# A change to a kernel

A Trainium2 kernel in raw Bass. Each change is traced through the code before it is run; then its result is given, and at the end why.

## The inputs

From the reference program:

~~~python
D_MODEL = 1024
BATCH = 1
SEQ = 1024
DEPTH = 2
DEC_BATCH = 8
DEC_SEQ = 4
PAST_LEN = 1024
PAGE_SIZE = 128
N_MIXERS = 2
N_SWA_LAYERS = (DEPTH + 1) // 2
N_MLA_LAYERS = DEPTH // 2
SWA_HEADS = 16
SWA_KV_HEADS = 4
SWA_GROUP = SWA_HEADS // SWA_KV_HEADS
SWA_HEAD_DIM = 64
WINDOW = 128
SWA_BLOCK = WINDOW
MLA_HEADS = 16
MLA_Q_LORA = 384
MLA_KV_LORA = 256
MLA_NOPE = 64
MLA_ROPE = 32
MLA_V = 64
MLA_Q_BLOCK = 128
ROPE_THETA = 10000.0
N_GROUPS = 8
EXPERTS_PER_GROUP = 8
N_EXPERTS = N_GROUPS * EXPERTS_PER_GROUP
TOP_K = 2
D_EXPERT = 256
MOE_BLOCK = 128
RMS_EPS = 1e-6
NEG_INF = -1e30
kernel_name = 'hybrid_swa_mla_hmoe_step'
~~~

The reference program's inputs, by name, type and shape:

~~~text
x_prompt: float32 [1, 1024, 1024]
x_sample: float32 [8, 4, 1024]
cache_swa_k: float32 [1, 8, 128, 4, 64]
cache_swa_v: float32 [1, 8, 128, 4, 64]
cache_mla_latent: float32 [1, 80, 128, 256]
cache_mla_krope: float32 [1, 80, 128, 32]
page_table: int32 [8, 8]
norm_attn: float32 [2, 1024]
norm_ffn: float32 [2, 1024]
norm_final: float32 [1024]
swa_w_qkv: float32 [1, 1024, 1536]
swa_b_qkv: float32 [1, 1536]
swa_sinks: float32 [1, 16]
swa_w_o: float32 [1, 1024, 1024]
swa_b_o: float32 [1, 1024]
mla_w_dqkv: float32 [1, 1024, 672]
mla_norm_q: float32 [1, 384]
mla_norm_kv: float32 [1, 256]
mla_w_uq: float32 [1, 384, 1536]
mla_w_uk: float32 [1, 256, 16, 64]
mla_w_uv: float32 [1, 256, 16, 64]
mla_w_o: float32 [1, 1024, 1024]
moe_w_group: float32 [2, 1024, 8]
moe_b_group: float32 [2, 8]
moe_w_expert: float32 [2, 1024, 64]
moe_b_expert: float32 [2, 64]
moe_w_gate: float32 [2, 64, 1024, 256]
moe_w_up: float32 [2, 64, 1024, 256]
moe_w_down: float32 [2, 64, 256, 1024]
~~~

## The kernel

This version passes the check below. Parts that the changes do not touch are left out, as marked.

~~~python
from contextlib import ExitStack
import numpy as np
import concourse.bass as bass
from concourse import mybir
F32 = mybir.dt.float32
I32 = mybir.dt.int32
ACT = mybir.ActivationFunctionType
ALU = mybir.AluOpType
AX = mybir.AxisListType
P = 128
D = 1024
SEQ = 1024
NB = 8
NT = 4
NS = NB * NT
PT = SEQ // P
TILES = PT + 1
ROWS = TILES * P
KC = D // P
HEADS = 16
KVH = 4
GRP = HEADS // KVH
HD = 64
WIN = 128
QKV = (HEADS + 2 * KVH) * HD
KVW = KVH * HD
# ... lines 27 to 37 left out
DE = 256
HALF = P // 2
EPAIRS = NE // 2
# ... lines 41 to 48 left out
def shape_constants():
# ... lines 50 to 56 left out
    sb = np.zeros((P, WIN + NT))
# ... lines 58 to 62 left out
    owner = np.zeros((P, HEADS))
# ... lines 64 to 75 left out
    rope = np.stack([np.cos(ang), np.sin(ang)], axis=2)
# ... lines 77 to 80 left out
    return {
# ... lines 82 to 84 left out
        "c_swa_dist": f(np.stack([swap(first), later, swap(later)], axis=1)),
        "c_swa_sample_bias": f(sb),
        "c_swa_owner": f(owner),
# ... lines 88 to 103 left out
def wait_if(eng, sem, n):
    if not isinstance(n, int) or n > 0:
        eng.wait_ge(sem, n)
def wait_apart(eng, sem, n, passed):
    eng.wait_ge(sem, n)
    eng.sem_inc(passed, 1)
class Chain:
    def __init__(self, eng, sem, per_tile=0):
        self.eng, self.sem, self.per_tile, self.base, self.n = eng, sem, per_tile, 0, 0
    def tile(self, t):
        self.base, self.n = t * self.per_tile, 0
    def link(self, ins):
        self.n += 1
        ins.then_inc(self.sem, 1)
        self.eng.wait_ge(self.sem, self.base + self.n)
# ... lines 119 to 122 left out
class Phase:
    def __init__(self, nc, stack, tag):
        self.nc, self.stack, self.tag, self.taken = nc, stack, tag, []
        stack.callback(self.release)
# ... lines 127 to 130 left out
    def sb(self, name, shape, dt=F32):
        return self.stack.enter_context(self.nc.sbuf_tensor(self.tag + name, shape, dt))
    def ps(self, name, shape, dt=F32):
        return self.stack.enter_context(self.nc.psum_tensor(self.tag + name, shape, dt))
    def sem(self, name):
        self.taken.append(self.nc.alloc_semaphore(self.tag + name))
        return self.taken[-1]
    def sems(self, name, n):
        return [self.sem(f"{name}{i}") for i in range(n)]
def swa_attention_phase(nc, io, dram, cst, space, outer):
    ident = cst["ident"]
    oT_all = space["oT"]
    PAIRS = HEADS // 2
    NU = PAIRS * PT
    with ExitStack() as stack:
        c = Phase(nc, stack, "a_")
        gain = c.sb("gain", [P, D])
        bias = c.sb("bias", [P, QKV])
        sink = c.sb("sink", [P, HEADS])
        nsink = c.sb("nsink", [P, HEADS])
        q = c.sb("q", [P, D])
        klast = c.sb("klast", [P, 2, KVW])
        v = c.sb("v", [P, 3, KVW])
        kc = c.sb("kc", [P, NB, KVW])
        vc = c.sb("vc", [P, NB, KVW])
        sbias = c.sb("sbias", [P, WIN + NT])
        owner = c.sb("owner", [P, HEADS])
        cache_in = c.sem("cache_in")
        ps_t = c.ps("ps_t", [P, 512])
        ps_q = c.ps("ps_q", [P, 512])
        ps_s = c.ps("ps_s", [P, 2, 2, 512])
        ps_p = c.ps("ps_p", [P, 4, P])
# ... lines 163 to 177 stand in the diff
            p = c.sb("p", [P, 2, 2, 2 * WIN])
            pT = c.sb("pT", [P, 2, 2, 2, 2, P])
# ... lines 180 to 186 stand in the diff
            x_in = c.sems("x_in", 2)
            sq_done, ms_done, rms_done, rstd_done, step_done, h_done = (c.sem(n) for n in (
                "sq_done", "ms_done", "rms_done", "rstd_done", "step_done", "h_done"))
            t_made, t_done = c.sem("t_made"), c.sem("t_done")
            qkv_made, q_done, kv_done, klast_done = c.sem("qkv_made"), c.sem("q_done"), c.sem("kv_done"), c.sem("klast_done")
            s_made, s_done, p_done = c.sem("s_made"), c.sem("s_done"), c.sem("p_done")
            pT_made, pT_done, o_made, o_done = (c.sem(n) for n in ("pT_made", "pT_done", "o_made", "o_done"))
            es_in, es_done, rden_done = c.sem("es_in"), c.sem("es_done"), c.sem("rden_done")
            chain, kv_out = c.sem("chain"), c.sem("kv_out")
            block = inner.enter_context(nc.Block(no_gpsimd_drain=True))
            rounds = {}
            order = [("h0", 0), ("h1", 0), ("k", 0), ("q0", 0), ("h0", 1), ("h1", 1)]
            for t in range(PT):
                order += [("r1", t - 1)] if t else []
                order += [("q1", t)] + ([("k", t + 1)] if t + 1 < PT else []) + [("r0", t)] + ([("q0", t + 1)] if t + 1 < PT else [])
                order += [("h0", t + 2), ("h1", t + 2)] if t + 2 <= PT else []
            order += [("r1", PT - 1)]
            for n, key in enumerate(order):
                rounds[key] = n
            @block.sync
            def _(eng):
# ... lines 208 to 211 left out
                for n in (2, 0, 1):
                    for k in range(0, KC, 2):
                        cols = slice(512 * n, 512 * n + 512)
                        eng.dma_start(w[:, k:k + 2, cols], wv[:, k:k + 2, cols]).then_inc(w_in[n], 16)
# ... lines 216 to 220 left out
                y = dram["expert_rows"].rearrange("(t k) d -> t k d", k=2)
                eng.wait_ge(zeroed, 1)
                for k in range(2):
                    eng.dma_start(y[SEQ + NS:ROWS, k], zeros[0:P - NS, :]).then_inc(stored, 16)
                eng.dma_start(dram["x0"][NS:P, :], zeros[0:P - NS, :]).then_inc(stored, 16)
                eng.dma_start(dram["x0"][0:NS, :], io["x_sample"].rearrange("b t d -> (b t) d")).then_inc(stored, 16)
                for t in range(2, TILES):
                    if t == 4:
                        eng.dma_start(kc[:], io["cache_swa_k"][0].rearrange("b w g d -> w b (g d)")).then_inc(cache_in, 16)
                        eng.dma_start(vc[:], io["cache_swa_v"][0].rearrange("b w g d -> w b (g d)")).then_inc(cache_in, 16)
                        eng.dma_start(sbias[:], io["c_swa_sample_bias"]).then_inc(cache_in, 16)
                        eng.dma_start(owner[:], io["c_swa_owner"]).then_inc(cache_in, 16)
                    eng.wait_ge(h_done, t - 1)
# ... lines 234 to 239 stand in the diff
                eng.dma_start(io["o_swa_v_prompt"][0, 0].rearrange("w g d -> w (g d)"), v[:, (PT - 1) % 3, :]).then_inc(kv_out, 16)
                eng.wait_ge(kv_out, 32)
                eng.wait_ge(const_in, 16 * len(others))
            @block.gpsimd
            def _(eng):
                eng.memset(cst["ones"][:], 1.0).then_inc(first_done, 1)
                eng.memset(kT[:, 2], 0.0).then_inc(first_done, 1)
                eng.memset(v[:, 2, :], 0.0).then_inc(first_done, 1)
                eng.memset(zeros[:], 0.0).then_inc(zeroed, 1)
                steps = 0
                def step(ins):
# ... lines 251 to 270 left out
            def _(eng):
                eng.dma_start(gain[:], io["norm_attn"][0:1, :].partition_broadcast(P)).then_inc(gain_in, 16)
                eng.dma_start(bias[:], io["swa_b_qkv"].partition_broadcast(P)).then_inc(small_in, 16)
                eng.dma_start(sink[:], io["swa_sinks"].partition_broadcast(P)).then_inc(small_in, 16)
# ... lines 275 to 277 left out
                def norm(t):
# ... lines 279 to 283 left out
                    eng.activation(junk[:], x[:, sl, :], ACT.Square, accum_out=ss[:, sl, :]).then_inc(sq_done, 1)
# ... lines 285 to 287 left out
                def turned(key, t):
                    eng.wait_ge(t_made, rounds[key, t] + 1)
                    src = ps_t[:].rearrange("p (c j) -> p c j", c=4)
# ... lines 291 to 310 left out
                def pT_out(m):
# ... lines 312 to 314 left out
                    eng.copy(pT[:, (m // 2) % 2, m % 2].rearrange("p s b j -> p (s b) j"), ps_p[:]).then_inc(pT_done, 1)
# ... lines 316 to 321 left out
                turned("h1", 0)
# ... lines 323 to 356 left out
            def _(eng):
                ch = Chain(eng, chain)
                def norm(t):
# ... lines 360 to 367 left out
                    if t:
                        eng.wait_ge(t_made, rounds["h1", t - 1] + 1)
                    eng.scalar_tensor_tensor(out=h[:], in0=x[:, sl, :], scalar=rstd[:, sl, :],
                                             in1=gain[:], op0=ALU.mult, op1=ALU.mult).then_inc(h_done, 1)
                def q_out(t, n):
                    eng.wait_ge(qkv_made, 3 * t + n + 2)
                    if t:
                        eng.wait_ge(t_made, rounds[f"q{n}", t - 1] + 1)
                    eng.scalar_tensor_tensor(out=q[:, 512 * n:512 * n + 512], in0=ps_q[:], scalar=HD ** -0.5,
                                             in1=bias[:, 512 * n:512 * n + 512], op0=ALU.mult, op1=ALU.add).then_inc(q_done, 1)
                def kv_parts(t):
                    eng.wait_ge(qkv_made, 3 * t + 1)
                    if t:
                        eng.wait_ge(t_made, rounds["k", t - 1] + 1)
# ... lines 382 to 384 left out
                    if t == PT - 1:
                        eng.tensor_tensor(klast[:, 0, :], ps_q[:, 0:KVW], bias[:, D:D + KVW], ALU.add).then_inc(klast_done, 1)
                    eng.tensor_tensor(v[:, t % 3, :], ps_q[:, KVW:], bias[:, D + KVW:], ALU.add).then_inc(kv_done, 1)
                    eng.tensor_tensor(kdup[:], k4(ps_q[:, 0:KVW]), k4(bias[:, D:D + KVW]), ALU.add).then_inc(kv_done, 1)
                def sample_out():
                    eng.wait_ge(qkv_made, 3 * PT + 1)
                    eng.wait_ge(t_made, rounds["q1", PT - 1] + 1)
# ... lines 392 to 394 left out
                    eng.tensor_tensor(klast[0:NS, 1, :], ps_q[2 * NS:3 * NS, 0:KVW], bias[0:NS, D:D + KVW], ALU.add).then_inc(klast_done, 1)
                    eng.wait_ge(o_made, 4 * (PT - 2))
                    eng.tensor_tensor(v[0:NS, PT % 3, :], ps_q[2 * NS:3 * NS, KVW:], bias[0:NS, D + KVW:], ALU.add).then_inc(kv_done, 1)
                def recips(t, half):
# ... lines 399 to 403 left out
                    if t:
                        eng.wait_ge(t_made, rounds[f"r{half}", t - 1] + 1)
                    eng.tensor_copy(rdw[:, half], tmp[:, a:a + 8].unsqueeze(2).to_broadcast([P, 8, HD])).then_inc(rden_done, 1)
                def rows_out(t, half):
                    eng.wait_ge(t_done, rounds[f"r{half}", t] + 1)
                    eng.wait_ge(o_made, 4 * t + 2 * half + 2)
                    eng.tensor_tensor(oT_all[:, 4 * half:4 * half + 4, P * t:P * t + P], ps_o[:], rdB[:, half], ALU.mult).then_inc(o_done, 1)
# ... lines 411 to 419 left out
                for m in range(NU):
# ... lines 421 to 425 left out
                    for j in range(2):
                        eng.scalar_tensor_tensor(out=s[:, u, j, :], in0=dist[:, kind, :], scalar=SLOPES[2 * i + j],
                                                 in1=ps_s[:, u, j, 0:2 * WIN], op0=ALU.mult, op1=ALU.add).then_inc(chain, 1)
# ... lines 429 to 459 left out
            def _(eng):
                def h_turn(t, half):
# ... lines 462 to 466 left out
                    ins.then_inc(t_made, 1)
                def q_turn(t, half):
# ... lines 469 to 474 left out
                    ins.then_inc(t_made, 1)
                def k_turn(t):
                    eng.wait_ge(kv_done, 2 * t + 2)
                    eng.wait_ge(t_done, rounds["k", t])
                    for g in range(KVH):
                        ins = eng.transpose(ps_t[:, P * g:P * g + P], kdup[:, g].rearrange("p a d -> p (a d)"), ident[:])
                    ins.then_inc(t_made, 1)
                def r_turn(t, half):
                    eng.wait_ge(rden_done, 2 * t + half + 1)
                    eng.wait_ge(t_done, rounds[f"r{half}", t])
                    for k in range(4):
                        ins = eng.transpose(ps_t[:, P * k:P * k + P], rdw[:, half, 2 * k:2 * k + 2].rearrange("p s d -> p (s d)"), ident[:])
                    ins.then_inc(t_made, 1)
                def project(t, step):
                    n, k = (2, 0, 1)[step // KC], step % KC
                    if k == 0:
                        eng.wait_ge(t_done, rounds["h1", t] + 1)
# ... lines 492 to 501 left out
                    ins = eng.matmul(ps_q[:], hT[:, t % 2, k, :], w[:, k, 512 * n:512 * n + 512], start=k == 0, stop=k == KC - 1)
                    if k == KC - 1:
                        ins.then_inc(qkv_made, 1)
                def project_sample(k):
                    if k == 0:
                        eng.wait_ge(t_done, rounds["h1", PT] + 1)
                        eng.wait_ge(q_done, 2 * PT)
                    for n in range(3):
                        ins = eng.matmul(ps_q[NS * n:NS * n + NS, :], hT[:, PT % 2, k, 0:NS], w[:, k, 512 * n:512 * n + 512],
# ... lines 511 to 513 left out
                def scores(m):
                    t, i = m // PAIRS, m % PAIRS
                    if i == 0:
                        eng.wait_ge(t_done, rounds["q0", t] + 1)
                    if i == 4:
                        eng.wait_ge(t_done, rounds["q1", t] + 1)
                    wait_if(eng, s_done, m - 1)
                    which = slice(0, 3, 2) if t % 3 == 0 else slice(t % 3 - 1, t % 3 + 1)
                    for j in range(2):
                        a = HD * j
                        ins = eng.matmul(ps_s[:, m % 2, j, 0:2 * WIN], qT[a:a + HD, t % 2, i, :], kT[a:a + HD, which, i // 2, :],
                                         start=True, stop=True)
                    ins.then_inc(s_made, 1)
                def turn(m):
                    eng.wait_ge(p_done, 2 * m + 2)
                    wait_if(eng, pT_done, m)
                    for j in range(2):
                        for b in range(2):
                            ins = eng.transpose(ps_p[:, 2 * j + b, :], p[:, m % 2, j, WIN * b:WIN * b + WIN], ident[:])
                    ins.then_inc(pT_made, 1)
                def values(n):
                    t, g = n // KVH, n % KVH
# ... lines 536 to 540 left out
                    for b, which in enumerate((low, high)):
                        for j in range(2):
                            ins = eng.matmul(ps_o[HD * j:HD * j + HD, 2 * (g % 2):2 * (g % 2) + 2, :], v[:, which, HD * g:HD * g + HD],
# ... lines 544 to 562 left out
                for t in range(PT):
                    step = 0
                    for i in range(PAIRS):
# ... lines 566 to 577 left out
                                project_sample(step)
                            step += 1
                        if i % 2 == 0 and m:
                            values(m // 2 - 1)
                        if i == 3 and t + 1 < PT:
                            k_turn(t + 1)
                        if i == 4:
                            r_turn(t, 0)
                        if i == 5 and t + 1 < PT:
                            q_turn(t + 1, 0)
                        if i >= 6 and t + 2 <= PT:
                            h_turn(t + 2, i - 6)
# ... lines 590 to 597 stand in the diff
    with ExitStack() as inner:
        c = Phase(nc, inner, "b_")
        vn = c.sb("vn", [NT, NB, KVW])
        sinkr = c.sb("sinkr", [P, 1])
        picked = c.sb("picked", [P, HEADS])
        qs = c.sb("qs", [P, NB, 2, 32])
        kT = c.sb("kT", [P, NB, 2, NK])
        s = c.sb("s", [P, NB, NK])
        nm, den, es, rden = (c.sb(n, [P, NB]) for n in ("nm", "den", "es", "rden"))
# ... lines 607 to 613 stand in the diff
        flat = ps_o[:].rearrange("p a j -> p (a j)")
        banks = [ps_s[:, n // 2, n % 2, :] for n in range(4)]
        rows = [banks[3 - half][:, 0:KVW].rearrange("p (b w) -> p b w", b=4) for half in range(2)]
        def rows_out(copy, odd):
            for j in range(2):
                for cc in range(2):
                    src = ps_p[HD * odd:HD * odd + HD].rearrange("p b (g r) -> p g b r", g=KVH)[:, :, :, 2 * NT * cc + NT * j:2 * NT * cc + NT * j + NT]
                    dst = oT_all[HD * j:HD * j + HD, cc::2, SEQ:SEQ + NS].rearrange("p g (b o t) -> p o g b t", o=2, t=NT)[:, odd]
                    copy(dst, src).then_inc(copied, 1)
        block = inner.enter_context(nc.Block(no_gpsimd_drain=True))
        @block.sync
        def _(eng):
            for b in range(NB):
                eng.dma_start(vn[:, b, :], v[NT * b:NT * b + NT, PT % 3, :]).then_inc(vn_in, 16)
            made = (("k", "cache_swa_k", klast[:, 1, :]), ("v", "cache_swa_v", v[:, PT % 3, :]))
            dst = {name: io[f"o_swa_{name}_sample"][0].rearrange("b w g d -> b w (g d)") for name, _, _ in made}
# ... lines 630 to 639 stand in the diff
            eng.wait_ge(wo_in, 16 * KC)
        @block.scalar
        def _(eng):
            for n in range(4):
                eng.wait_ge(kT_made, n + 1)
                eng.copy(kT[:, 2 * n:2 * n + 2, :, 0:WIN], banks[n].rearrange("p (b g w) -> p b g w", b=2, g=2)).then_inc(kT_done, 1)
            for b in range(NB):
                eng.wait_ge(nm_done, b // 3 + 1)
                eng.activation(s[:, b, :], s[:, b, :], ACT.Exp, bias=nm[:, b:b + 1], accum_out=den[:, b:b + 1]).then_inc(p_done, 1)
            eng.activation(es[:], es[:], ACT.Exp).then_inc(es_done, 1)
            eng.wait_ge(oT_made, 1)
            rows_out(eng.copy, 1)
        @block.vector
        def _(eng):
# ... lines 654 to 656 left out
            for g in range(KVH):
                r = slice(HD * (g % 2), HD * (g % 2) + HD)
                src = flat[0:HD, NS * GRP * g:NS * GRP * (g + 1)].rearrange("p (j b t) -> p b j t", j=GRP, b=NB)
                eng.tensor_copy(qs[r, :, g // 2, 0:GRP * NT].rearrange("p b (j t) -> p b j t", j=GRP), src).then_inc(q_done, 1)
            eng.wait_ge(q_made, 2)
            for g in range(KVH):
                r = slice(HD * (g % 2), HD * (g % 2) + HD)
                src = ps_p[0:HD, 0, NS * g:NS * g + NS].rearrange("p (b t) -> p b t", b=NB)
                eng.tensor_copy(kT[r, :, g // 2, WIN:], src).then_inc(kn_done, 1)
            ch.link(eng.tensor_tensor(picked[:], sink[:], owner[:], ALU.mult))
            ch.link(eng.tensor_reduce(sinkr[:], picked[:], AX.X, ALU.add))
            for n in range(3):
                nb = min(3, NB - 3 * n)
                at = slice(3 * n, 3 * n + nb)
# ... lines 671 to 677 left out
            ch.link(eng.memset(oT_all[:, :, SEQ + NS:], 0.0))
            for half in range(2):
                eng.wait_ge(pT_made, half + 1)
                eng.tensor_copy(pT[:, 4 * half:4 * half + 4].rearrange("p b r -> p (b r)"),
                                (ps_t[:] if half else ps_p[:].rearrange("p a j -> p (a j)"))).then_inc(pT_done, 1)
                eng.tensor_copy(pnT[:, 4 * half:4 * half + 4].rearrange("p b r -> p (b r)"), (flat if half else ps_q[:])[0:NT]).then_inc(pT_done, 1)
# ... lines 684 to 686 left out
            for half in range(2):
                at = slice(4 * half, 4 * half + 4)
                eng.wait_ge(o_made, half + 1)
                eng.tensor_tensor(o[:, at, :], rows[half], rden[:, at].unsqueeze(2).to_broadcast([P, 4, HD]), ALU.mult).then_inc(o_done, 1)
# ... lines 691 to 693 left out
        def _(eng):
            def keep_busy(n):
                for _ in range(n):
                    eng.transpose(ps_t[:, 0:P], ident[:], ident[:])
            def o_turn(n):
                eng.wait_ge(o_done, n // 2 + 1)
                return eng.transpose(ps_p[:, n, :], o[:, 2 * n:2 * n + 2, :].rearrange("p b d -> p (b d)"), ident[:])
            for h in range(HEADS):
                ins = eng.transpose(flat[0:HD, NS * h:NS * h + NS], q[0:NS, HD * h:HD * h + HD], ident[0:NS, 0:NS])
            ins.then_inc(q_made, 1)
            for g in range(KVH):
                ins = eng.transpose(ps_p[0:HD, 0, NS * g:NS * g + NS], klast[0:NS, 1, HD * g:HD * g + HD], ident[0:NS, 0:NS])
            ins.then_inc(q_made, 1)
            eng.wait_ge(cache_in, 64)
            for n in range(4):
                for i in range(4):
                    ins = eng.transpose(banks[n][:, P * i:P * i + P], kc[:, 2 * n + i // 2, P * (i % 2):P * (i % 2) + P], ident[:])
                ins.then_inc(kT_made, 1)
            eng.wait_ge(q_done, KVH)
            eng.wait_ge(kn_done, KVH)
            for b in range(NB):
# ... lines 715 to 717 left out
                for g in range(KVH):
                    r = slice(HD * (g % 2), HD * (g % 2) + HD)
# ... lines 720 to 730 left out
            eng.wait_ge(vn_in, 16 * NB)
# ... lines 732 to 744 left out
def tail_phase(nc, io, dram, cst, layer, space, lg, gates):
# ... lines 746 to 748 left out
    oT_all, xr, w_o, misc = space["oT"], space["xr"], space["w_o"], space["misc"]
# ... lines 750 to 752 left out
    b_out, junk = misc[:, 2 * D:3 * D], misc[:, 3 * D:4 * D]
    b_o = io["swa_b_o"]
    with ExitStack() as stack:
# ... lines 756 to 789 left out
        cols = c.sb("cols", [P, 2, EPAIRS])
# ... lines 791 to 806 left out
        norm_in, wr_in, b_r_in, wiped = c.sem("norm_in"), c.sem("wr_in"), c.sem("b_r_in"), c.sem("wiped")
        x_in, x1_out, h_out = c.sems("x_in", 2), c.sems("x1_out", 2), c.sems("h_out", 2)
        (yo_made, biased, x1_done, sq_done, ms_done, rms_done, ho_done, hoT_made, hoT_done, r_made, r_done, oh_done, cum_made,
         tbl_in, tbl_made, toks_done, rows_done, exp_in, exp_done, chain) = (c.sem(n) for n in (
# ... lines 811 to 814 left out
        (xT_made, xT_done, gu_made, act_done, h_done, hT_made, hT_done, y_made, y0_done, y1_done, ov_in, ov_made, over_done) = (
            c.sem(n) for n in ("xT_made", "xT_done", "gu_made", "act_done", "h_done", "hT_made", "hT_done",
                               "y_made", "y0_done", "y1_done", "ov_in", "ov_made", "over_done"))
        (v_w_in, v_x_in, v_y_out, v_ix, v_xT_made, v_xT_done, v_gu_made, v_act_done, v_h_done, v_hT_made, v_hT_done, v_y_made,
         v_y_done, v_passed) = (c.sem("v_" + n) for n in (
             "w_in", "x_in", "y_out", "ix", "xT_made", "xT_done", "gu_made", "act_done", "h_done", "hT_made", "hT_done", "y_made",
             "y_done", "passed"))
        last_in = c.sem("last_in")
# ... lines 823 to 829 left out
        block = stack.enter_context(nc.Block(no_gpsimd_drain=True))
# ... lines 831 to 840 left out
        def _(eng):
# ... lines 842 to 885 left out
            if layer == 0:
                eng.wait_ge(space["caches_out"], 32)
# ... lines 888 to 938 left out
        def _(eng):
# ... lines 940 to 950 left out
            for i, t in enumerate(ORDER):
# ... lines 952 to 954 left out
                for n in range(2):
# ... lines 956 to 959 left out
                    eng.activation(junk[:, a], x1[:, sl, a], ACT.Square, accum_out=ss[:, sl, n:n + 1]).then_inc(sq_done, 1)
# ... lines 961 to 1007 left out
            if layer:
                eng.wait_ge(x1_out[0], 16 * 5)
                eng.wait_ge(x1_out[1], 16 * 4)
                eng.dma_start(space["x_last"], dram["x_ffn"].rearrange("(t p) d -> p t d", p=P)).then_inc(last_in, 16)
                eng.dma_start(space["gain_last"], io["norm_final"].rearrange("(a d) -> a d", a=1).partition_broadcast(P)).then_inc(last_in, 16)
# ... lines 1013 to 1016 left out
        def _(eng):
# ... lines 1018 to 1095 left out
            def place(i):
# ... lines 1097 to 1104 left out
                for k, ids in enumerate((cst["aid"], aid1)):
                    eng.tensor_scalar(slots[:, k, :], cst["iota"][:], val[:, t, k:k + 1], None, ALU.is_equal).then_inc(tbl_in, 1)
                    eng.tensor_scalar(cols[:, k, :], fold[:, k, :], ids[:, t:t + 1], None, ALU.mult).then_inc(tbl_in, 1)
# ... lines 1108 to 1420 left out
def mla_projection_phase(nc, io, dram, cst, gates, cT, krT, c_sample, w_uv, first, first_at, qT_out):
# ... lines 1422 to 1426 left out
    with ExitStack() as stack:
# ... lines 1428 to 1434 left out
        junk = c.sb("junk", [P, D])
# ... lines 1436 to 1447 left out
        ps_t = c.ps("ps_t", [P, D])
        ps_a = c.ps("ps_a", [P, 2, 512])
        ps_q = c.ps("ps_q", [P, 3, 512])
        ps_c = c.ps("ps_c", [P, 512])
        KB = DQ - 512
        wq_in, wv_in = c.sem("wq_in"), c.sem("wv_in")
        x_in, c_out = c.sems("x_in", 2), c.sems("c_out", 2)
        x2_out, w_in = c.sems("x2_out", 2), c.sem("w_in")
        (x2_done, sq_done, ms_done, rms_done, h_done, hT_made, hT_done, a_made, a_done, sq2_done, ms2_done, rms2_done, c_done,
         cT_made, cT_done, q_made, q_done, qr_done, qT_made, qT_done, chain) = (c.sem(n) for n in (
# ... lines 1458 to 1466 left out
        block = stack.enter_context(nc.Block(no_gpsimd_drain=True))
# ... lines 1468 to 1504 left out
        def _(eng):
            eng.activation(table_row[:], cst["ones"][:, 0:1], ACT.Sqrt)
            qh = dram["q_heads"].rearrange("h d (t p) -> t d h p", p=P)
            def norm(i):
# ... lines 1509 to 1512 left out
                eng.activation(junk[:], x[:, sl, :], ACT.Square, accum_out=ss[:, 0:1]).then_inc(sq_done, 1)
                eng.wait_ge(ms_done, i + 1)
                eng.activation(rms[:, 0:1], ms[:, 0:1], ACT.Sqrt).then_inc(rms_done, 1)
            def hT_out(i):
                eng.wait_ge(hT_made, i + 1)
                wait_if(eng, a_made, i)
                eng.copy(hT[:], ps_t[:].rearrange("p (c j) -> p c j", c=KC)).then_inc(hT_done, 1)
# ... lines 1520 to 1528 left out
            def squares(i):
# ... lines 1530 to 1532 left out
                eng.activation(junk[0:r, 0:QL], a[0:r, 0:QL], ACT.Square, accum_out=ss[0:r, 1:2]).then_inc(sq2_done, 1)
                eng.wait_ge(sq2_done, 2 * i + 1)
                eng.activation(junk[0:r, 0:KVL], a[0:r, QL:QL + KVL], ACT.Square, accum_out=ss[0:r, 2:3]).then_inc(sq2_done, 1)
# ... lines 1536 to 1545 left out
            def q_out(i):
# ... lines 1547 to 1549 left out
                if ORDER[i] == PT:
                    for j in range(4):
                        eng.activation(flat[0:NS, CB * j:CB * j + CB], ps_q[NS * j:NS * j + NS, 0, 0:CB], ACT.Copy, scale=SC).then_inc(q_done, 1)
                else:
                    eng.activation(flat, ps_q[:].rearrange("p a b -> p (a b)"), ACT.Copy, scale=SC).then_inc(q_done, 1)
            def qT_copy(i, half):
# ... lines 1556 to 1559 left out
                eng.copy(qT[:, 8 * half:8 * half + 8, 0:r], ps_t[0:QD, :].rearrange("p (h j) -> p h j", h=8)[:, :, 0:r]).then_inc(qT_done, 1)
# ... lines 1561 to 1743 left out
def mla_prompt_phase(nc, io, dram, cst, cT, krT, oT_all, w_uv, wk, ahead, qT_out):
# ... lines 1745 to 1770 left out
    with ExitStack() as stack:
# ... lines 1772 to 1782 left out
        ps_s = c.ps("ps_s", [P, 2, SEQ])
        ps_p = c.ps("ps_p", [P, SEQ])
        ps_o = c.ps("ps_o", [P, 2, 512])
        wk_in, rot_in, ahead_in = c.sem("wk_in"), c.sem("rot_in"), c.sem("ahead_in")
        q_in = c.sems("q_in", 2)
        (v_made, v_done, kn_made, kn_done, s_made, nm_done, p_done, pT_half, pT_made, pT_done, pT2_done, rden_done, rd_made, rd_done,
         chain) = (
            c.sem(n) for n in ("v_made", "v_done", "kn_made", "kn_done", "s_made", "nm_done", "p_done", "pT_half",
# ... lines 1791 to 1794 left out
        def _(eng):
# ... lines 1796 to 1800 left out
            for cc in range(PAIRS):
                if cc >= 2:
                    eng.wait_ge(s_made, NU * (cc - 1))
                eng.dma_start(qT[:, cc % 2], dram["q_heads"][2 * cc:2 * cc + 2, :, 0:SEQ].rearrange("h d s -> d h s")).then_inc(q_in[cc % 2], 16)
# ... lines 1805 to 1813 left out
        def _(eng):
            for t in range(PT):
                eng.wait_ge(v_made, t + 1)
                eng.copy(v[:, t, :], ps_s[:, t % 2, :]).then_inc(v_done, 1)
            def keys_out(cc, half):
                cols = slice(512 * half, 512 * half + 512)
                eng.wait_ge(kn_made, 2 * cc + half + 1)
                eng.copy(kT[0:NOPE, cc % 2, 0, cols], ps_s[0:NOPE, half, 512:]).then_inc(kn_done, 1)
# ... lines 1822 to 1831 left out
            def probs_out(m):
# ... lines 1833 to 1840 left out
                eng.copy(pT[g][:, s, blocks(n, 0, b), :], ps_p[:, at:at + P * b].rearrange("p (t j) -> p t j", j=P)).then_inc(pT_done, 1)
            def recips_out(r):
# ... lines 1843 to 1845 left out
                eng.copy(rdB[:, r % 2, :], ps_s[:, 0, 512:]).then_inc(rd_done, 1)
# ... lines 1847 to 1862 left out
        def _(eng):
            ch = Chain(eng, chain)
            def keys_out(cc, half):
                cols = slice(512 * half, 512 * half + 512)
                eng.wait_ge(kn_made, 2 * cc + half + 1)
                eng.tensor_copy(kT[0:NOPE, cc % 2, 1, cols], ps_s[NOPE:P, half, 512:]).then_inc(kn_done, 1)
            def probs_out(m):
# ... lines 1870 to 1874 left out
                eng.tensor_copy(pT[g][:, s, blocks(n, 4, n + 1), :],
                                ps_p[:, 512:P * n + P].rearrange("p (t j) -> p t j", j=P)).then_inc(pT2_done, 1)
            def recips(r):
# ... lines 1878 to 1880 left out
                eng.tensor_copy(rdw[:, r % 2], rden[:, r % 2].unsqueeze(3).to_broadcast([P, 4, 2, HD])).then_inc(rden_done, 1)
            def rows_out(r):
# ... lines 1883 to 1885 left out
                if g:
                    eng.tensor_tensor(oT_all[:, cc, 2 * P:6 * P], ps_o[:, 1, :], rdB[:, 1, :], ALU.mult).then_inc(o_done[1], 1)
                else:
                    ch.link(eng.tensor_tensor(oT_all[:, cc, 6 * P:SEQ], ps_o[:, 0, 0:2 * P], rdB[:, 0, 0:2 * P], ALU.mult))
                    eng.tensor_tensor(oT_all[:, cc, 0:2 * P], ps_o[:, 0, 2 * P:], rdB[:, 0, 2 * P:], ALU.mult).then_inc(o_done[0], 1)
            keys_out(0, 0)
            keys_out(0, 1)
            for m in range(NU * PAIRS):
# ... lines 1894 to 1898 left out
                eng.tensor_reduce(nm[:, u:u + 1], ps_s[:, m % 2, 0:width], AX.X, ALU.max, negate=True).then_inc(nm_done, 1)
# ... lines 1900 to 2012 left out
def mla_sample_phase(nc, io, dram, cst, cT, krT, c_sample, oT_all, w_uv, w_uk, ahead, w_o):
# ... lines 2014 to 2022 left out
    with ExitStack() as stack:
# ... lines 2024 to 2043 left out
        ps_s = c.ps("ps_s", [P, SEQ])
        ps_p = c.ps("ps_p", [P, SEQ])
        ps_n = c.ps("ps_n", [P, 512])
        ps_o = c.ps("ps_o", [P, 512])
        w_o_in = c.sem("w_o_in")
        even_in, odd_in, third_in = c.sems("even_in", 6), c.sems("odd_in", 6), c.sems("third_in", 2)
        (wT_made, wT0_done, wT1_done, ql_made, ql_done, t_made, tA_done, tD_done, s_made, sn_done, p_done, pT_made, pA_done, pD_done,
         o_made, o_done, oT_made, oT_done, y_made, y_done, chain, den_done, s_half) = (c.sem(n) for n in (
             "wT_made", "wT0_done", "wT1_done", "ql_made", "ql_done", "t_made", "tA_done", "tD_done", "s_made", "sn_done", "p_done",
             "pT_made", "pA_done", "pD_done", "o_made", "o_done", "oT_made", "oT_done", "y_made", "y_done", "chain", "den_done", "s_half"))
        block = stack.enter_context(nc.Block(no_gpsimd_drain=True))
# ... lines 2055 to 2077 left out
        def _(eng):
# ... lines 2079 to 2081 left out
            def latents_out(i, groups):
                for g in groups:
                    j, k = g // 6, (g - 6 if g >= 6 else g)
                    eng.wait_ge(t_made, TURNED * i + g + 1)
                    eng.copy(cpT[:, j, :, 256 * k:256 * k + 256], ps_a[:, g % 2, :].rearrange("p (c j) -> p c j", c=2)).then_inc(tA_done, 1)
            latents_out(0, (0, 1, 2, 3, 6, 7, 8, 9))
            for i in range(BP):
                if i + 1 < BP:
                    latents_out(i + 1, (0, 1, 2, 3))
                if i == 1:
                    for k in range(0, KC, 2):
                        eng.dma_start(w_o[:, k:k + 2, :], io["mla_w_o"][0].rearrange("(c p) n -> p c n", p=P)[:, k:k + 2, :]).then_inc(w_o_in, 16)
# ... lines 2094 to 2097 left out
                for half in range(2):
                    cols = slice(512 * half, 512 * half + 512)
                    eng.activation(p[:, cols], ps_s[:, cols], ACT.Exp, bias=nm[:, 3:4], accum_out=den[:, half:half + 1]).then_inc(p_done, 1)
# ... lines 2101 to 2103 left out
                eng.copy(pT[:, 0:4, :].rearrange("p a r -> p (a r)"), ps_p[:, 0:512]).then_inc(pA_done, 1)
# ... lines 2105 to 2108 left out
        def _(eng):
# ... lines 2110 to 2115 left out
            eng.tensor_copy(w_ukT[:, 4:8].rearrange("p h c j -> p (h c j)"), ps_p[:]).then_inc(wT1_done, 1)
# ... lines 2117 to 2125 left out
            def rope_out(i):
                for half in range(2):
                    eng.wait_ge(t_made, TURNED * i + 5 + half)
                    eng.tensor_copy(rpT[:, 512 * half:512 * half + 512], ps_a[0:QD, half, :]).then_inc(tD_done, 1)
            rope_out(0)
            for i in range(BP):
# ... lines 2132 to 2147 left out
                eng.tensor_copy(pT[:, 4:8, :].rearrange("p a r -> p (a r)"), ps_p[:, 512:]).then_inc(pD_done, 1)
                eng.tensor_copy(pnT[:], ps_n[0:NS, P:2 * P]).then_inc(pD_done, 1)
                eng.wait_ge(o_made, i + 1)
                eng.tensor_scalar(ol[:], ps_o[:, 0:KVL], rden[:, 1:2], None, ALU.mult).then_inc(o_done, 1)
# ... lines 2152 to 2156 left out
            eng.tensor_copy(oT_all[:, :, SEQ:SEQ + NS], ps_p[:, 0:HEADS // 2 * NS].rearrange("p (c r) -> p c r", r=NS)).then_inc(y_done, 1)
        @block.tensor
        def _(eng):
# ... lines 2160 to 2181 left out
            def turn(i, groups):
                for g in groups:
# ... lines 2184 to 2200 left out
                    ins.then_inc(t_made, 1)
            turn(0, range(TURNED))
            eng.wait_ge(ql_done, 1)
            for i in range(BP):
# ... lines 2205 to 2207 left out
                for half in range(2):
                    cols = slice(512 * half, 512 * half + 512)
# ... lines 2210 to 2261 left out
def final_phase(nc, io, dram, cst, gates, space):
# ... lines 2263 to 2265 left out
    with ExitStack() as stack:
# ... lines 2267 to 2270 left out
        junk = c.sb("junk", [P, 2, D])
        ss, ms, rms, rstd = (c.sb(n, [P, T]) for n in ("ss", "ms", "rms", "rstd"))
        ps = c.ps("ps", [P, 4, D])
        chain, y_in, stored = c.sem("chain"), c.sems("y_in", T), c.sem("stored")
        w_done, made, x3_done, sq_done, ms_done, rms_done, y_done = (c.sem(n) for n in (
# ... lines 2276 to 2291 left out
        def _(eng):
            for t in range(T):
# ... lines 2294 to 2296 left out
                eng.activation(junk[0:r, t % 2], x[0:r, t, :], ACT.Square, accum_out=ss[0:r, t:t + 1]).then_inc(sq_done, 1)
# ... lines 2298 to 2332 left out
OUTPUTS = [
    ("o_y_prompt", (1, SEQ, D)), ("o_y_sample", (NB, NT, D)),
    ("o_swa_k_prompt", (1, 1, WIN, KVH, HD)), ("o_swa_v_prompt", (1, 1, WIN, KVH, HD)),
    ("o_swa_k_sample", (1, NB, WIN, KVH, HD)), ("o_swa_v_sample", (1, NB, WIN, KVH, HD)),
# ... lines 2337 to 2339 left out
def reserve_rows(nc, outer, layer):
    right = lambda n, sh: outer.enter_context(nc.sbuf_tensor(n, sh, F32, side="right"))
    return {"oT": right(f"oT_all{layer}", [P, KC, ROWS])}
def reserve_projection(nc, outer, space, layer):
    space["w_o"] = outer.enter_context(nc.sbuf_tensor(f"w_o{layer}", [P, KC, D], F32, side="right"))
def reserve_norms(nc, outer, space, layer):
    right = lambda n, sh: outer.enter_context(nc.sbuf_tensor(n, sh, F32, side="right"))
    space["xr"], space["misc"] = right(f"xr{layer}", [P, 3 * D]), right(f"misc{layer}", [P, 4 * D])
# ... lines 2348 to 2355 left out
def reserve_ring(nc, outer, space, layer):
    outer.enter_context(nc.sbuf_tensor(f"first{layer}", [P, 2 * 3 * KC * DE], F32, side="right"))
    first_at = nc.sbuf_top
    space["ring"] = nc.alloc_sbuf_tensor_at(f"ring{layer}", [P, RING, 2, 3, KC * DE], F32, offset=first_at)
    flat = space["ring"][:].rearrange("p a s n f -> p (a s n f)")
    space["x_last"] = flat[:, 0:TILES * D].rearrange("p (t d) -> p t d", t=TILES)
    space["gain_last"] = flat[:, TILES * D:TILES * D + D]
    space["next"] = first_parts(flat)
    return space["next"], first_at
def build(nc, io):
    dram = {
# ... lines 2367 to 2372 left out
        "o_sample": nc.dram_tensor("o_sample", (NB, NT, HEADS, HD), F32).ap(),
    }
    with ExitStack() as stack:
        c = Phase(nc, stack, "")
        cst = {
            "ident": c.sb("ident", [P, P]), "before": c.sb("before", [P, P]), "iota": c.sb("iota", [P, P]),
            "ones": c.sb("ones", [P, P]), "causal": c.sb("causal", [P, P]),
            "rope": c.sb("rope", [P, TILES, 2, ROPE // 2]), "valid": c.sb("valid", [P, TILES]),
            "aid": c.sb("aid", [P, TILES]), "rank": c.sb("rank", [P, EPG]),
        }
        lg = c.sb("lg", [P, TILES, NG + NE])
        gates = c.sb("gates", [P, 2, TILES])
        for layer in range(2):
# ... lines 2386 to 2392 stand in the diff
                        a = lambda n, sh: lat.enter_context(nc.sbuf_tensor(n, sh, F32))
                        cT, krT, c_sample = a("cT", [P, 2, ROWS]), a("krT", [QD, ROWS]), a("c_sample", [NS, KVL])
                        w_uv, w_uk = a("w_uv", [P, 2, HEADS * HD]), a("w_uk", [P, 2, HEADS * NOPE])
                        ahead = {"qn": a("qn", [P, HEADS // 2, NS]), "qr": a("qr", [QD, HEADS, NS]), "mask": a("mask", [P, NB // 2, NS])}
                        ahead["table"] = lat.enter_context(nc.sbuf_tensor("table", [1, NB * PAGES], I32))
                        qT_out = Phase(nc, lat, "l_").sem("qT_out")
                        mla_projection_phase(nc, io, dram, cst, gates, cT, krT, c_sample, w_uv, first, first_at, qT_out)
                        mla_prompt_phase(nc, io, dram, cst, cT, krT, space["oT"], w_uv, w_uk, ahead, qT_out)
                        reserve_projection(nc, outer, space, layer)
                        mla_sample_phase(nc, io, dram, cst, cT, krT, c_sample, space["oT"], w_uv, w_uk, ahead, space["w_o"])
                reserve_norms(nc, outer, space, layer)
                first, first_at = reserve_ring(nc, outer, space, layer)
                tail_phase(nc, io, dram, cst, layer, space, lg, gates)
                if layer:
                    final_phase(nc, io, dram, cst, gates, space)
INPUTS = [
    "x_prompt", "x_sample", "cache_swa_k", "cache_swa_v", "cache_mla_latent", "cache_mla_krope", "page_table",
    "norm_attn", "norm_ffn", "norm_final", "swa_w_qkv", "swa_b_qkv", "swa_sinks", "swa_w_o", "swa_b_o",
# ... lines 2411 to 2419 left out
    io = {}
    for name, a in arrays.items():
        io[name] = nc.dram_tensor(name, a.shape, mybir.dt.from_np(a.dtype), kind="ExternalInput").ap()
    for name, shape in OUTPUTS:
        io[name] = nc.dram_tensor(name, shape, F32, kind="ExternalOutput").ap()
# ... lines 2425 to 2427 left out
~~~

## The check

Each version is built for the chip and then run in the instruction-level simulator with its race detector on. The run must end, and the outputs must be finite and agree with the reference within bounds. A version can fail by a data race, a semaphore race, a deadlock, NaN or inf, wrong values, a read of memory that it has not written, or a refusal by the build. The simulator fills memory that was never written with NaN and refuses most reads of bytes that still belong to an earlier tile.

## Change 1, to the kernel above

~~~diff
--- before.py
+++ after.py
@@ -163,15 +163,15 @@
         ps_o = c.ps("ps_o", [P, 4, P])
         with ExitStack() as inner:
             c = Phase(nc, inner, "a_")
+            w_o_early = nc.alloc_sbuf_tensor_at("w_o_early", [P, KC, D], F32, offset=nc.sbuf_top - KC * D * 4)
+            early = lambda n, sh: inner.enter_context(nc.sbuf_tensor("a_" + n, sh, F32, side="right"))
+            x, junk, h, zeros = early("x", [P, 2, D]), early("junk", [P, D]), early("h", [P, D]), early("zeros", [P, D])
+            kdup = early("kdup", [P, KVH, 2, HD])
             w = c.sb("w", [P, KC, QKV])
             dist = c.sb("dist", [P, 3, 2 * WIN])
-            x = c.sb("x", [P, 2, D])
-            junk = c.sb("junk", [P, D])
             ss, ms, rms, rstd = (c.sb(n, [P, 2, 1]) for n in ("ss", "ms", "rms", "rstd"))
-            h = c.sb("h", [P, D])
             hT = c.sb("hT", [P, 2, KC, P])
             root = c.sb("root", [P, 5, 1])
-            kdup = c.sb("kdup", [P, KVH, 2, HD])
             qT = c.sb("qT", [P, 2, KC, P])
             kT = c.sb("kT", [P, 3, KVH, P])
             s = c.sb("s", [P, 2, 2, 2 * WIN])
@@ -180,7 +180,6 @@
             nm, den, tmp, esink = (c.sb(n, [P, HEADS]) for n in ("nm", "den", "tmp", "esink"))
             rdw = c.sb("rdw", [P, 2, 8, HD])
             rdB = c.sb("rdB", [P, 2, 4, P])
-            zeros = c.sb("zeros", [P, D])
             table_row = c.sb("table_row", [P, 1])
             w_in, small_in = c.sems("w_in", 3), c.sem("small_in")
             ident_in, gain_in, const_in, zeroed, first_done, stored = (c.sem(n) for n in ("ident_in", "gain_in", "const_in", "zeroed", "first_done", "stored"))
@@ -234,6 +233,12 @@
                     if t == PT:
                         eng.wait_ge(stored, 64)
                     eng.dma_start(x[:, t % 2, :], xp[t] if t < PT else dram["x0"][:]).then_inc(x_in[t % 2], 16)
+                eng.wait_ge(t_made, rounds[("h1", PT)] + 1)
+                for n in range(2):
+                    for k in range(0, KC, 2):
+                        cols = slice(512 * n, 512 * n + 512)
+                        eng.dma_start(w_o_early[:, k:k + 2, cols],
+                                      io["swa_w_o"][0].rearrange("(c p) n -> p c n", p=P)[:, k:k + 2, cols]).then_inc(space["wo_in"], 16)
                 eng.wait_ge(klast_done, 1)
                 eng.dma_start(io["o_swa_k_prompt"][0, 0].rearrange("w g d -> w (g d)"), klast[:, 0, :]).then_inc(kv_out, 16)
                 eng.wait_ge(kv_done, 2 * PT)
@@ -590,8 +595,8 @@
                 values(NU // 2 - 1)
                 r_turn(PT - 1, 1)
         reserve_projection(nc, outer, space, 0)
-        swa_sample_attention(nc, io, dram, cst, oT_all, space["w_o"], space["caches_out"], stack, q, klast, v, sink, (kc, vc, sbias, owner, cache_in), ps_t, ps_q, ps_s, ps_p, ps_o)
-def swa_sample_attention(nc, io, dram, cst, oT_all, w_o, caches_out, stack, q, klast, v, sink, cached, ps_t, ps_q, ps_s, ps_p, ps_o):
+        swa_sample_attention(nc, io, dram, cst, oT_all, space["wo_in"], space["caches_out"], stack, q, klast, v, sink, (kc, vc, sbias, owner, cache_in), ps_t, ps_q, ps_s, ps_p, ps_o)
+def swa_sample_attention(nc, io, dram, cst, oT_all, wo_in, caches_out, stack, q, klast, v, sink, cached, ps_t, ps_q, ps_s, ps_p, ps_o):
     ident = cst["ident"]
     NK = WIN + NT
     kc, vc, bias, owner, cache_in = cached
@@ -607,7 +612,7 @@
         pT = c.sb("pT", [P, NB, P])
         pnT = c.sb("pnT", [NT, NB, P])
         o = c.sb("o", [P, NB, HD])
-        vn_in, outs, wo_in = c.sem("vn_in"), c.sem("outs"), c.sem("wo_in")
+        vn_in, outs = c.sem("vn_in"), c.sem("outs")
         (q_made, q_done, kn_done, kT_made, kT_done, s_made, nm_done, es_done, p_done, pT_made, pT_done, o_made, o_done, oT_made, copied,
          chain) = (c.sem(n) for n in ("q_made", "q_done", "kn_done", "kT_made", "kT_done", "s_made", "nm_done", "es_done", "p_done",
                                       "pT_made", "pT_done", "o_made", "o_done", "oT_made", "copied", "chain"))
@@ -630,10 +635,6 @@
             for name, _, new in made:
                 for b in range(NB):
                     eng.dma_start(dst[name][b, WIN - NT:, :], new[NT * b:NT * b + NT, :]).then_inc(outs, 16)
-            for n in range(2):
-                for k in range(0, KC, 2):
-                    cols = slice(512 * n, 512 * n + 512)
-                    eng.dma_start(w_o[:, k:k + 2, cols], io["swa_w_o"][0].rearrange("(c p) n -> p c n", p=P)[:, k:k + 2, cols]).then_inc(wo_in, 16)
             for name, src, _ in made:
                 eng.dma_start(dst[name][:, 0:WIN - NT, :], io[src][0].rearrange("b w g d -> b w (g d)")[:, NT:, :]).then_inc(caches_out, 16)
             eng.wait_ge(outs, 16 * 2 * NB)
@@ -2386,7 +2387,7 @@
             with ExitStack() as outer:
                 space = reserve_rows(nc, outer, layer)
                 if layer == 0:
-                    space["caches_out"] = c.sem("caches_out")
+                    space["caches_out"], space["wo_in"] = c.sem("caches_out"), c.sem("wo_in")
                     swa_attention_phase(nc, io, dram, cst, space, outer)
                 else:
                     with ExitStack() as lat:
~~~

### Trace

1. Hunks in order.
   - Hunk 1 adds `w_o_early`, 32768 B per partition, at `nc.sbuf_top - KC * D * 4`. It moves `x`, `junk`, `h`, `zeros` and `kdup` to `side="right"`.
   - Hunk 2 drops the left `zeros`.
   - Hunk 3 adds to sync a wait on `t_made` and eight DMAs into `w_o_early`, on `space["wo_in"]`.
   - Hunk 4 passes `wo_in` in place of `w_o`.
   - Hunk 5 drops the phase-local `wo_in`.
   - Hunk 6 removes the eight old DMAs into `w_o`.
   - Hunk 7 allocates `wo_in` in `build`.

2. Where do the bytes lie? `reserve_ring` takes `first_at = nc.sbuf_top` right after a right-side allocation, so `sbuf_top` is the low edge of the right stack. Call it T, just below `oT_all0`. `w_o_early` is [T-32768, T). The right tensors follow from T down: `x` 8192, `junk` 4096, `h` 4096, `zeros` 4096, `kdup` 4·2·64·4 = 2048, together 22528. The overlay is deliberate. The lowest 10240 B of `w_o_early` lie under no right tensor, so the left stack must end below T-32768.

3. The left stack in bytes.
   - Build: five 512 B tables 2560, `rope` 1152, `valid` 36, `aid` 36, `rank` 32, `lg` 9·72·4 = 2592, `gates` 72. Sum 6480.
   - Outer `a_`: 4096 + 6144 + 64 + 64 + 4096 + 2048 + 3072 + 8192 + 8192 + 528 + 64 = 36560.
   - Inner: `w` 49152, `dist` 3072, four statistics 32, `hT` 8192, `root` 20, `qT` 8192, `kT` 6144, `s` 4096, `p` 4096, `pT` 8192, four head tensors 256, `rdw` 4096, `rdB` 4096, `table_row` 4. Sum 99640.
   - Total 142680. Rounding every tensor to 32 B adds 232, giving 142912.

4. Does that reach the overlay? The Trainium skill's SBUF page gives about 208 KiB usable after the descriptor scratch, about 212,800 B. `oT_all0` takes 8·1152·4 = 36864, so T is about 176,000 counted from the usable base, and T-32768 about 143,200. The left stack ends at 142912 at worst, leaving about 300 B. The fit is thin, but it holds with that size. `rdB` and `table_row` remain outside `w_o_early`.

5. Does the later `w_o` occupy the same bytes? On leaving `inner`, the right tensors are released and the edge returns to T. `reserve_projection(nc, outer, space, 0)` then takes [P, 8, 1024], again 32768 B, at T-32768. Shape and layout equal those of `w_o_early`, so `w_o[:, k, :]` names what the DMAs wrote. In between nothing printed allocates on the right, and the `b_` tensors on the left are kept below the reservation by the allocator. The data written under the early name are real bytes, not unwritten ones.

6. Is the threshold a correct count? Replaying `order`: n = 0..5 are h0/0, h1/0, k/0, q0/0, h0/1, h1/1. For t = 0 come q1/0, k/1, r0/0, q0/1, h0/2, h1/2, so h1/2 is 11. A middle trip t = 1 adds r1/0, q1/1, k/2, r0/1, q0/2, h0/3, h1/3, so h1/3 is 18. Each further t up to 6 adds seven. At t = 6, h1/8 is 11 + 42 = 53, so the wait is for 54. Each helper increments `t_made` once at its last transpose. The printed PE loop issues `k_turn(t + 1)` at i = 3, `r_turn(t, 0)` at 4, `q_turn(t + 1, 0)` at 5 and `h_turn(t + 2, i - 6)` at 6 and 7, which follows the order. Value 54 is therefore reached by `h_turn(8, 1)`.

7. Are `h` and `x` dead at 54? The last write of `h` is norm(8) on vector, which signals `h_done`. Its last readers are the h0 and h1 turns of tile 8, the latter giving 54. The same vector instruction is the last printed read of `x[:, 0]`; its completion precedes `h_done`. Tile 7 in slot 1 was consumed earlier on that engine. The last DMA into `x` fed norm(8), so it had landed too.

8. Is `junk` dead? ACT writes it in `norm(t)` and signals `sq_done`; the statistic passes through `rstd` into `h`. Thus the tile 8 square finished before `h_done` for tile 8. No other printed instruction of this block uses `junk`. The waits inside the norm are partly left out.

9. Is `kdup` dead? The last `kv_parts` is for tile 7. `k_turn(7)` reads it at t = 6, i = 3, before h1/8 on the PE queue. The Trainium skill's TensorE page states that MATMULs complete in program order, so 54 covers those reads. `sample_out` is printed writing `klast` and `v`; nothing printed there touches `kdup`.

10. Is `zeros` still being read by DMAs? Two stores go to the expert rows and one to `x0`, plus the `x_sample` copy: four increments of 16, 64 in all. At t = 8, sync does `eng.wait_ge(stored, 64)` before loading `x0`. Only the full total passes it, so all source reads have ended before sync reaches the new DMAs. Its memset is ordered by `zeroed`.

11. Can sync hang at the new wait? It has already issued the tile 8 load, which is the input that h1/8 needs. The `klast` and `v` stores come after, waited for only through `kv_out` on sync itself. No printed PE, ACT or vector wait needs those stores, and slot 1 of `v`, read by the prompt store, is not slot 2 that `sample_out` writes. No cycle forms.

12. The semaphore: 2 columns halves × 4 k pairs = 8 DMAs, 8·16 = 128. The retained `eng.wait_ge(wo_in, 16 * KC)` asks for 128. No smaller wait is printed, so sharing by DMAs in flight is harmless. `wo_in` belongs to the build phase, as `caches_out` does, and is not released with the `a_` semaphores while increments are pending. The removed DMAs carried no wait; the `outs` and `caches_out` DMAs keep their counts.

13. Can phase `b_` touch the bytes while DMAs still land? `w_o` was reserved before its tensors were taken, and its reader is the tail, after the sync block has met 128. Operand legality: plain fp32 HBM to SBUF copies, 128 partitions, disjoint columns for the eight. Both are satisfied.

14. Forecast: a pass is likely. The riskiest access is the DMA into `w_o_early` over `h`, `kdup` and the 10240 lower bytes. The wait for `rounds[("h1", PT)] + 1` closes the first two and the byte sum closes the last with about 300 B. What remains is the exact usable size and the left-out lines that might use `junk` or `x`.

Verdict before the run: it passes the check (chance of passing: 82 in 100).

### Result

The version read memory that it had not written, or went out of bounds.

~~~text
RuntimeError: Attempt to read data for sbuf tensor w_o0 (id: 55) accessed memory that's potentially conflicting with
  - w_o_early_49 (line 166, 
~~~

## Trying a fix

The message, cut after "line 166", refuses a read through `w_o0` (id 55) because its bytes conflict with `w_o_early_49`; line 166 belongs to `w_o_early`. Change 1 sends the eight DMAs into `w_o_early` at T-32768. After `inner` closes, `reserve_projection(nc, outer, space, 0)` allocates a second tensor, `w_o0`, over those 32768 B and puts it in `space["w_o"]`, which `tail_phase` reads. Hunk 6 removed the only printed writes into `w_o`, so the bytes still belong to `w_o_early`. Equal addresses and layout, step 5's argument, do not transfer that ownership. The repair must make the reader use the written tensor while `w_o0` keeps the space reserved. One assignment after the reservation does both, as `reserve_ring` does with `first{layer}` and `ring`. No other printed reader needs it.

~~~diff
--- before.py
+++ after.py
@@ -596,4 +596,5 @@
                 r_turn(PT - 1, 1)
         reserve_projection(nc, outer, space, 0)
+        space["w_o"] = w_o_early
         swa_sample_attention(nc, io, dram, cst, oT_all, space["wo_in"], space["caches_out"], stack, q, klast, v, sink, (kc, vc, sbias, owner, cache_in), ps_t, ps_q, ps_s, ps_p, ps_o)
 def swa_sample_attention(nc, io, dram, cst, oT_all, wo_in, caches_out, stack, q, klast, v, sink, cached, ps_t, ps_q, ps_s, ps_p, ps_o):
~~~

`tail_phase` now reads the tensor that the DMAs wrote, and the unread `w_o0` still keeps later `sbuf_tensor` allocations off its bytes. Counts, waits and space totals do not change: `wo_in` still reaches 128 before the sample block ends. The remaining risk is a hidden second fault: a left-out use of `junk` or `x`, or a race reported only at the end. Since the run got as far as reading the projection weights, a pass is likely. Chance of passing: 88 in 100.

The patched version passed the check.

The run confirms that one handle for writing and reading satisfies the check; the patched version was not run on a chip. The patch only quiets the check: addresses, data and waits stay, and the early load is kept. "The only printed writes into `w_o`" is too wide: `mla_sample_phase` also writes its `w_o`, layer 1's tensor. That `tail_phase` reads it is a guess at left-out lines; only its `space["w_o"]` is printed.

## Why change 1 failed

The deciding rule comes from the check: most reads of bytes that still belong to another tensor are refused, even when the addresses and the shape agree.

Before the change, the eight DMAs wrote through the same `w_o` that was handed on in `space["w_o"]`, so writer and reader shared one handle.

On a chip the failing version should read the right weights (not run): an SBUF operand is a start address with steps, per the Trainium skill's SBUF page, and `eng.wait_ge(wo_in, 16 * KC)` waits for the full 128. Only the checker objects.

The trace in hindsight. Step 5 went wrong. It found both tensors at T-32768 and concluded that "`w_o[:, k, :]` names what the DMAs wrote". That holds for addresses, but ownership by tensor was never tested, although the stated check refuses "most reads of bytes that still belong to an earlier tile". Listing, for each handle, its printed writers and the phases it is handed to would have shown the split.

The passing code also prints the safe form: in `reserve_ring`, one tensor reserves the lowest part of the space and another supplies every view that is handed on. The patched version follows it.

Step 14 then ranked the write over `h`, `kdup` and the lower bytes as the riskiest access and left out the later read under a new name. Step 13 checked when the DMAs land, but not whose bytes the tail reads. Recounted, the threshold 54 of step 6 and the total 128 of step 12 hold, and so do the 142912 bytes and the margin of about 300 bytes of steps 3 and 4, given the usable size that step 4 takes.

To carry over. When a change prefetches into space that is reserved again later, check that the later reads use the same tensor handle as the early writes. Equal offset and shape do not satisfy this simulator's ownership check.
